# A change to a kernel

A Trainium2 kernel in raw Bass. Each change is traced through the code before it is run; then its result is given, and at the end why.

## The inputs

From the reference program:

~~~python
D_MODEL = 1024
BATCH = 1
SEQ = 512
DEPTH = 1
CHUNK = 64
N_HEADS = D_MODEL // 128
HEAD_DIM = 64
ATT_W = N_HEADS * HEAD_DIM
Q_BLOCK = 128
CONV_C = D_MODEL // 2
CONV_K = 31
PEER_HEADS = 8
PEER_DK = 128
PEER_DHALF = PEER_DK // 2
N_KEYS = 128
N_EXPERTS = N_KEYS * N_KEYS
PEER_TOPK = 16
PEER_BLOCK = 128
ALPHA = (2.0 * DEPTH) ** 0.25
BETA = (8.0 * DEPTH) ** -0.25
LN_EPS = 1e-5
SPLIT_SIZES = (ATT_W, ATT_W, ATT_W, N_HEADS, CONV_C, CONV_C, D_MODEL, D_MODEL)
IN_WIDTH = int(sum(SPLIT_SIZES))
kernel_name = "hybrid_fox_conformer_peer_block"
_drawn_inputs = setup_inputs
def setup_inputs(seed: int = 0) -> dict:
    key = jax.random.key(seed)
    ks = jax.random.split(key, 24)
    f32 = jnp.float32
    nrm = lambda k, shp: jax.random.normal(k, shp, f32)
    L, D = DEPTH, D_MODEL
    return {
        "x": nrm(ks[0], (BATCH, SEQ, D)),
        "c": nrm(ks[1], (BATCH, D)),
        "w_mod": nrm(ks[2], (L, D, 6 * D)) * (0.5 * D ** -0.5),
        "b_mod": nrm(ks[3], (L, 6 * D)) * 0.02,
        "w_in": nrm(ks[4], (L, D, IN_WIDTH)) * D ** -0.5,
        "b_f": jax.random.uniform(ks[5], (L, N_HEADS), f32, 1.0, 5.0),
        "conv_w": nrm(ks[6], (L, CONV_K, CONV_C)) * CONV_K ** -0.5,
        "conv_b": nrm(ks[7], (L, CONV_C)) * 0.02,
        "conv_ln_g": 1.0 + 0.02 * nrm(ks[8], (L, CONV_C)),
        "conv_ln_b": 0.02 * nrm(ks[9], (L, CONV_C)),
        "w_attn_out": nrm(ks[10], (L, ATT_W, D)) * (ATT_W ** -0.5 * BETA),
        "w_conv_out": nrm(ks[11], (L, CONV_C, D)) * (CONV_C ** -0.5 * BETA),
        "w_out": nrm(ks[12], (L, D, D)) * (D ** -0.5 * BETA),
        "ln1_g": 1.0 + 0.02 * nrm(ks[13], (L, D)),
        "ln1_b": 0.02 * nrm(ks[14], (L, D)),
        "peer_wq": nrm(ks[15], (L, D, PEER_HEADS * PEER_DK)) * D ** -0.5,
        "peer_sub_keys": nrm(ks[16], (L, 2, N_KEYS, PEER_DHALF)) * PEER_DHALF ** -0.5,
        "peer_u": nrm(ks[17], (L, N_EXPERTS, D)) * D ** -0.5,
        "peer_v": nrm(ks[18], (L, N_EXPERTS, D)) * BETA,
        "ln2_g": 1.0 + 0.02 * nrm(ks[19], (L, D)),
        "ln2_b": 0.02 * nrm(ks[20], (L, D)),
    }
def setup_inputs(seed=0):
    import zlib
    import numpy as np
    out = dict(_drawn_inputs(seed))
    spreads = {}
    factors = {'conv_b': 3.061, 'conv_ln_g': 3.967, 'conv_ln_b': 4.261, 'ln2_g': 2.835, 'ln2_b': 2.949}
    for name, (base, spread) in spreads.items():
        noise = np.random.default_rng([zlib.crc32(name.encode()), seed]).standard_normal(out[name].shape)
        drawn = base * np.exp(spread * noise) if base else spread * noise
        out[name] = __import__('jax').numpy.asarray(drawn.astype(out[name].dtype))
    for name, factor in factors.items():
        out[name] = (out[name] * factor).astype(out[name].dtype)
    return out
~~~

## The kernel

This version passes the check below. Parts that the changes do not touch are left out, as marked.

~~~python
from contextlib import ExitStack
import concourse.bass as bass
from concourse import mybir
F32 = mybir.dt.float32
F32R = mybir.dt.float32r
I32 = mybir.dt.int32
U32 = mybir.dt.uint32
ALU = mybir.AluOpType
ACT = mybir.ActivationFunctionType
AX = mybir.AxisListType.X
P = 128
D = 1024
T = 512
KD = D // P
TT = T // P
HEADS = 8
DH = 64
# ... lines 18 to 23 left out
NK = 128
# ... lines 25 to 29 left out
HALF = D // 2
Q0, K0, F0, V0, C0, G0 = 0, 4, 8, 9, 13, 21
Y0, O0, W0, NBLK = 37, 45, 53, 61
RAW = 4
SPL = 3
STREAM = [("mod", 0), ("mod", 8), ("mod", 1), ("mod", 9), ("w", 0), ("mod", 2), ("w", 1), ("mod", 10), ("w", 2)]
# ... lines 36 to 43 left out
NCAND = sum(na * nb for _, na, nb in RECTS)
CH = NK
GR = 8
TD = TT - 1
TN = TD * P
TB = 32
NTB = TN // TB
TOK = 4
WIDE = 8
NBT = P // TOK
NG = CH // GR
# ... lines 55 to 71 stand in the diff
        base = (nc.sbuf_base + 31) // 32 * 32
        def sb(name, shape, dt, kb):
            return nc.alloc_sbuf_tensor_at(name, shape, dt, offset=base + int(kb * KB))
        def sem(name):
            return ctx.enter_context(nc.semaphore(name))
        bank = [ctx.enter_context(nc.psum_tensor(f"bank{i}", [P, 512], F32)) for i in range(8)]
        act_hi = sb("act_hi", [P, KD, T], F32R, 0)
        act_lo = sb("act_lo", [P, KD, T], F32R, 16)
        raw = sb("raw", [P, RAW, D], F32, 32)
        whi = sb("whi", [P, SPL, D], F32R, 48)
        wlo = sb("wlo", [P, SPL, D], F32R, 60)
        whi0 = sb("whi0", [P, D], F32R, 141)
        wlo0 = sb("wlo0", [P, D], F32R, 145)
        xres = sb("xres", [P, TT, D], F32, 72)
# ... lines 86 to 95 left out
        rows1 = sb("rows1", [P, 3, D], F32, 120)
# ... lines 97 to 100 left out
        xn = sb("xn", [P, TT, D], F32, 149)
# ... lines 102 to 104 left out
        cs = sb("cs", [P, D], F32, 197)
# ... lines 106 to 108 left out
        gelz = sb("gelz", [P, PS, TN], F32, 88)
        x2s = sb("x2s", [P, D], F32, 100)
        sc2 = sb("sc2", [P, 2 * PH, NK], F32, 112)
        stage = sb("stage", [P, 2, NK, TB], F32, 120)
        eq = sb("eq", [P, 2, TOPK, NCAND], F32, 192)
# ... lines 114 to 136 stand in the diff
        def small(name, shape, dt):
            n = 4
            for s in shape[1:]:
                n *= s
# ... lines 141 to 143 left out
        ident = small("ident", [P, P], F32)
# ... lines 145 to 155 left out
        idxN = small("idxN", [P, SLOTS], I32)
        idxT = small("idxT", [P, P], I32)
        own_g = small("own_g", [P, SLOTS], F32)
        own_a = small("own_a", [P, SLOTS], F32)
        assert cur[0] <= nc.sbuf_usable_end - base, cur[0]
# ... lines 161 to 168 left out
        sel = sb("sel", [P, 2, PH, TOPK], F32, 109.5)
        gsum = sb("gsum", [P, 2, PH], F32, 110.5)
        selI = sb("selI", [P, 2, P], I32, 111)
        cand = sb("cand", [P, PH, NCAND], F32, 184)
# ... lines 173 to 179 stand in the diff
        c_in = sem("c_in")
        raw_in = [sem(f"raw_in{i}") for i in range(RAW)]
        raw_free = sem("raw_free")
# ... lines 183 to 257 left out
        gel_out = [sem(f"gel_out{i}") for i in range(2)]
        back_in = [sem(f"back_in{i}") for i in range(3)]
        ug_in = [sem(f"ug_in{i}") for i in range(RING)]
        dot_r = sem("dot_r")
        own_gel = sem("own_gel")
        own_w = sem("own_w")
        wT_mm = sem("wT_mm")
        wz_r = sem("wz_r")
        vg_in = [sem(f"vg_in{i}") for i in range(RING)]
        quad_mm = sem("quad_mm")
        u_in = [sem(f"u_in{i}") for i in range(RAW)]
# ... lines 269 to 271 left out
        u_mm = sem("u_mm")
        gel_r = sem("gel_r")
        w_mul = sem("w_mul")
        w_hi = sem("w_hi")
        w_lo = sem("w_lo")
        v_in = [sem(f"v_in{i}") for i in range(VR)]
# ... lines 278 to 282 left out
        pv_add = sem("pv_add")
# ... lines 284 to 286 left out
        class Chain:
            def __init__(self, eng, s):
                self.eng, self.s, self.n = eng, s, 0
            def link(self, ins):
                self.n += 1
                ins.then_inc(self.s, 1)
                self.eng.wait_ge(self.s, self.n)
        def need(eng, s, value):
            if value > 0:
                eng.wait_ge(s, value)
        def v_slot(n, last):
            if last and 8 <= n < 12:
                return vhi2[:, n - 8, :], vlo2[:, n - 8, :]
            return vhi[:, n % VR, :], vlo[:, n % VR, :]
        def v_before(n, last):
            if last and n >= 8:
                return n - 8 if n >= 12 else None
            return n - VR
# ... lines 305 to 311 stand in the diff
        by_act = [n for n in TILES if n not in by_dve]
        def z_wait(pe, n):
            last = [m for m in TILES if m < n and z_bank[m] == z_bank[n]]
# ... lines 315 to 323 left out
        S_AT = (0, PRE_S, 2 * PRE_S, 3 * PRE_S + PRE_L)
        def on_pool(c):
            return any(c - c0 - 2 in SEARCHING for c0 in S_AT)
        def low_before(c):
            theirs = sum(on_pool(i) for i in range(c))
# ... lines 329 to 331 left out
        def _(sp):
            sp.dma_start(cs[:], cb.broadcast_to([P, D])).then_inc(c_in, 16)
            for s in range(RAW):
                sp.dma_start(raw[:, s, :], w_modt[STREAM[s][1]]).then_inc(raw_in[s], 16)
                sp.dma_start(xres[:, s, :], x[s * P:(s + 1) * P, :]).then_inc(x_in[s], 16)
            for dst, src in ((bmod[:], b_modc), (bf[:], b_fc), (convw[:], conv_wc), (convv[:], conv_vec)):
                sp.dma_start(dst, src).then_inc(small_in, 16)
            def stream(s):
                kind, n = STREAM[s]
                if s >= RAW:
                    sp.wait_ge(raw_free, s - RAW + 1)
                sp.dma_start(raw[:, s % RAW, :], w_modt[n] if kind == "mod" else wblk[n]).then_inc(raw_in[s % RAW], 16)
            s_f = AT_STREAM[("w", C0 + 2)]
            for s in range(RAW, s_f):
                stream(s)
            sp.wait_ge(f_ready, 1)
            for h in range(HEADS):
                sp.dma_start(qa[DH:DH + 1, h, :], frow[h:h + 1, 0, :]).then_inc(aug_in, 16)
                sp.dma_start(ka[DH + 1:DH + 2, h, :], frow[h:h + 1, 1, :]).then_inc(aug_in, 16)
            for s in range(s_f, len(STREAM)):
                stream(s)
            sp.wait_ge(const_r, 2)
            for side in range(2):
                sp.dma_start(keys[side * DH:(side + 1) * DH, side * NK:(side + 1) * NK],
                             keys_t[side]).then_inc(small_in, 16)
            def load_u(c):
                vector, pool_own = low_before(c - RAW + 1)
                need(sp, u_lo, vector)
# ... lines 360 to 366 stand in the diff
            sp.wait_ge(raw_free, len(STREAM))
# ... lines 368 to 420 stand in the diff
            for k in range(GR):
                load_v(NG - 1, k, 1)
            for i, t in enumerate((TD, 0, 1)):
                sp.wait_ge(y_p, i + 1)
                r = (t + 1) % TT * P
                sp.dma_start(out[r:r + P, :], xfin[:, t, :]).then_inc(y_out, 16)
            for half in range(2):
                sp.wait_ge(y_r, half + 1)
                cut = slice(half * HALF, (half + 1) * HALF)
                sp.dma_start(out[TD * P:TT * P, cut], xfin[:, TD - 1, cut]).then_inc(y_out, 16)
            sp.wait_ge(y_out, 16 * (TT + 1))
        @block.gpsimd
        def _(pool):
            ch = Chain(pool, pch)
            ch.link(nc.gpsimd.memset(ident[:], 0.0))
            ch.link(nc.gpsimd.affine_select(out=ident[:], in_=ident[:], compare_op=ALU.not_equal, fill=1.0,
# ... lines 437 to 461 left out
            for i in range(2):
                pool.dma_start(rows1[:, 1 + i, :], rows[i:i + 1].broadcast_to([P, D])).then_inc(row_in, 16)
# ... lines 464 to 482 left out
            def low_u(c):
                pool.wait_ge(u_hi, c + 1)
                nc.gpsimd.tensor_tensor(wlo[:, c % SPL, :], raw[:, c % RAW, :], whi[:, c % SPL, :].bitcast(F32),
                                        ALU.subtract).then_inc(u_lo_pool, 1)
# ... lines 487 to 509 left out
            for n in range(P):
                tok = n % 4 * QUAD + n // 4
                if n < RING:
                    pool.wait_ge(dot_r, SLOTS - RING + n + 1)
# ... lines 514 to 519 left out
            for i, t in enumerate((TD, 0, 1)):
                pool.wait_ge(xa_r, 6 + i + 1)
                nc.gpsimd.tensor_tensor(xfin[:, t, :], acc[:, t, :], rows2[:, 2, :], ALU.add).then_inc(y_p, 1)
        @block.scalar
        def _(act):
            ch = Chain(act, ach)
            def hi(n):
                s = AT_STREAM[("w", n)]
                act.wait_ge(raw_in[s % RAW], 16 * (s // RAW + 1))
                need(act, blk_mm, n - SPL + 1 if n > SPL else 0)
                nc.scalar.activation(w_parts(n)[0][:, :], raw[:, s % RAW, :], ACT.Copy).then_inc(blk_hi, 1)
# ... lines 531 to 533 left out
            def modulated(sh, sc, first, biased):
                for kd in range(KD):
                    act.wait_ge(mod_r, biased + (kd if first == 0 else 0) + 1)
                    act.wait_ge(xT_mm, first + kd + 1)
# ... lines 538 to 540 left out
                    act.wait_ge(u_raw, first + kd + 1)
# ... lines 542 to 556 left out
            for n in range(G0):
                if n > 1:
                    hi(n + 2)
                if n < F0:
                    act.wait_ge(blk_mm, n + 1)
                    dst = qa if n < K0 else ka
                    for r in range(2):
                        ins = nc.scalar.activation(dst[0:DH, 2 * (n % 4) + r, :],
                                                   bank[z_bank[n]][r * DH:(r + 1) * DH, :], ACT.Copy,
                                                   scale=DH ** -0.5 if n < K0 else 1.0)
                    ins.then_inc(z_act, 1)
# ... lines 568 to 650 left out
            for half in range(2):
                root(3 + half, slice(2 * half, 2 * half + 2))
# ... lines 653 to 656 left out
            for n in range(W0, NBLK):
# ... lines 658 to 661 left out
                if n == W0:
                    act.wait_ge(xs_mm, 1)
                    for half in range(2):
                        nc.scalar.activation(x2s[:, half * HALF:(half + 1) * HALF], bank[2 + half][:, :],
                                             ACT.Copy).then_inc(xs_r, 1)
            def part_u(c):
                act.wait_ge(u_in[c % RAW], 16 * (c // RAW + 1))
                need(act, u_mm, c - SPL + 1)
                nc.scalar.activation(whi[:, c % SPL, :], raw[:, c % RAW, :], ACT.Copy).then_inc(u_hi, 1)
# ... lines 671 to 677 stand in the diff
                if c:
                    gelu(c - 1)
                if c + 2 < CH:
                    part_u(c + 2)
            def gates(t, b):
                n = NBT * (t - 1) + b
                blk, t0 = n // (TB // TOK), b % (TB // TOK) * TOK
# ... lines 685 to 691 left out
                if t0 == TB - TOK:
                    act.wait_ge(gt_sb, n + 1)
                    act.dma_start(gates_dram[blk], stage[:, s]).then_inc(stage_out[s], 16)
# ... lines 695 to 707 stand in the diff
            selecting(0, 0)
            c0 = PRE_S
            for t in range(1, TT):
                selecting(t, c0)
                c0 += PRE_S
                if t > 1:
                    laying(t - 1, c0)
                    c0 += PRE_L
            laying(TT - 1, c0)
            def part_w(c, k):
                act.wait_ge(w_mul, c + 1)
                nc.scalar.activation(eh[:, k, :], wf[:, k % 2, :], ACT.Copy).then_inc(w_hi, 1)
            def part_v(g, n, last=False):
                act.wait_ge(v_in[n % VR], 16 * (4 * g + n // VR + 1))
                before = v_before(n, last)
                if before is not None:
                    need(act, v_mm, 16 * g + before + 1)
# ... lines 725 to 731 stand in the diff
                if j >= 4:
# ... lines 733 to 747 stand in the diff
                    elif not last:
                        part_v(g + 1, k - 5)
                    if k and not last:
                        part_w(GR * g + GR + k - 1, k - 1)
            for k in range(4, GR - 1):
                part_w(k, k)
            for g in range(NG):
                group(g, g == NG - 1)
            for i, t in enumerate((TD, 0, 1, 2)):
                root(5 + i, slice(t, t + 1))
                if i < 3:
                    act.wait_ge(scale_r, 5 + i)
                    nc.scalar.activation(acc[:, t, :], acc[:, t, :], ACT.Copy,
                                         scale=sq[:, 2, t:t + 1]).then_inc(xa_r, 1)
        @block.vector
        def _(dve):
# ... lines 764 to 766 left out
            def until(n):
                while done[0] <= AT_STREAM[("w", n)]:
                    entry()
            def entry():
                s = done[0]
                kind, n = STREAM[s]
                dve.wait_ge(raw_in[s % RAW], 16 * (s // RAW + 1))
                if kind == "mod":
# ... lines 775 to 985 left out
            def gate_bank(t, half):
                cut = slice(half * HALF, (half + 1) * HALF)
# ... lines 988 to 992 left out
            def plus_x(t, half):
                cut = slice(half * HALF, (half + 1) * HALF)
# ... lines 995 to 1041 left out
            def low_u(c):
                if on_pool(c):
                    return
                dve.wait_ge(u_hi, c + 1)
                nc.vector.tensor_tensor(wlo[:, c % SPL, :], raw[:, c % RAW, :],
                                        whi[:, c % SPL, :].bitcast(F32), ALU.subtract).then_inc(u_lo, 1)
            def dot(j):
                dve.wait_ge(ug_in[j % RING], 16 * (j // RING + 1))
                nc.vector.scalar_tensor_tensor(out=ring[:, j % RING, :], in0=ring[:, j % RING, :], scalar=1.0,
                                               in1=x2s[:], op0=ALU.mult, op1=ALU.mult,
                                               accum_out=own_a[:, j:j + 1]).then_inc(dot_r, 1)
            dots = iter(range(SLOTS))
# ... lines 1054 to 1077 left out
            def select(t, c0):
                split = [0]
                def ahead():
                    if split[0] < PRE_S:
                        low_u(c0 + split[0] + 2)
                        for _ in range(DOT_S[split[0]] if t else 0):
                            dot(next(dots))
                        split[0] += 1
                ahead()
                dve.wait_ge(sc_mm, t + 1)
                best([bank[4 + h // 2][:, (h % 2) * 256 + s * NK:(h % 2) * 256 + (s + 1) * NK] for h, s in both],
                     [sv[:, h, s, :] for h, s in both], [si[:, h, s, :] for h, s in both],
                     [sc2[:, 2 * h + s, :] for h, s in both], ahead, sc_read)
                link(nc.vector.tensor_copy(sif[:], si[:]))
                link(nc.vector.tensor_scalar(sif[:, :, 0, :], sif[:, :, 0, :], float(NK), None, ALU.mult))
                for src, dst in ((sv, cand), (sif, ecand)):
                    off = 0
                    for a, na, nb in RECTS:
                        shape = [P, PH, na, nb]
                        last = nc.vector.tensor_tensor(
                            dst[:, :, off:off + na * nb].rearrange("p h (a b) -> p h a b", b=nb),
                            src[:, :, 0, a:a + na].unsqueeze(3).broadcast_to(shape),
# ... lines 1100 to 1110 stand in the diff
                nc.vector.tensor_tensor(cv[:], cv[:], gsum[:, 1, :].unsqueeze(2).broadcast_to([P, PH, TOPK]),
                                        ALU.subtract).then_inc(gate_sub, 1)
                def compare(h):
                    shape = [P, TOPK, NCAND]
                    nc.vector.tensor_tensor(eq[:, h % 2], posf[:, h, :].unsqueeze(2).broadcast_to(shape),
                                            iota[:, 0:NCAND].unsqueeze(1).broadcast_to(shape),
                                            ALU.is_equal).then_inc(eq_r, 1)
                def numbered(h):
                    dve.wait_ge(eq_r, 8 * t + (h + 1))
                    nc.vector.tensor_tensor(eq[:, h % 2], eq[:, h % 2],
                                            ecand[:, h, :].unsqueeze(1).broadcast_to([P, TOPK, NCAND]),
# ... lines 1122 to 1125 left out
                for h in heads:
                    ahead()
# ... lines 1128 to 1156 left out
            def one_hots(t, o):
                shape = [P, WIDE, NK]
                n = P // WIDE * (t - 1) + o
                need(dve, gt_mm, 2 * n - 2)
                row = one[o % 2]
                part = slice(o * WIDE, (o + 1) * WIDE)
                keys_of = iota[:].unsqueeze(1).broadcast_to(shape)
                link(nc.vector.tensor_tensor(row[:, 1], selT[:, 0, part].unsqueeze(2).broadcast_to(shape), keys_of,
                                             ALU.is_equal))
                nc.vector.tensor_tensor(row[:, 0], selT[:, 1, part].unsqueeze(2).broadcast_to(shape), keys_of,
                                        ALU.is_equal)
                nc.vector.tensor_tensor(row[:, 1], row[:, 1], selT[:, 2, part].unsqueeze(2).broadcast_to(shape),
                                        ALU.mult).then_inc(one_r, 1)
            def laying(t, c0):
                one_hots(t, 0)
# ... lines 1172 to 1179 stand in the diff
            transposed(0)
            dve.wait_ge(xs_r, 2)
            c0 = PRE_S
            for t in range(1, TT):
                select(t, c0)
                c0 += PRE_S
                if t > 1:
                    laying(t - 1, c0)
                    c0 += PRE_L
# ... lines 1189 to 1203 stand in the diff
                                        ALU.subtract).then_inc(w_lo, 1)
            def low_v(g, n, last=False):
                dve.wait_ge(v_hi, 16 * g + n + 1)
                hi_slot, lo_slot = v_slot(n, last)
                nc.vector.tensor_tensor(lo_slot, vraw[:, n % VR, :], hi_slot.bitcast(F32),
                                        ALU.subtract).then_inc(v_lo, 1)
            def wait_sum(g, half, t):
                if t < TD - 1 or (g == NG - 1 and half == 1):
                    dve.wait_ge(pv_mm, 2 * (TD - 1) * g + (TD - 1) * half + t + 1)
                else:
                    dve.wait_ge(v_mm, 16 * g + GR * half + GR)
            def add(g, half, first):
                for t in range(TD):
# ... lines 1217 to 1223 stand in the diff
                        nc.vector.tensor_tensor(dst, dst, src, ALU.add).then_inc(pv_add, 1)
            def residual(t, half):
                cut = slice(half * HALF, (half + 1) * HALF)
                dve.wait_ge(pv_add, 2 * TD * (NG - 1))
                link(nc.vector.tensor_tensor(acc[:, t, cut], acc[:, t, cut], rows2[:, 0, cut], ALU.mult))
                return nc.vector.scalar_tensor_tensor(out=xfin[:, t, cut], in0=xfin[:, t, cut], scalar=ALPHA,
                                                      in1=acc[:, t, cut], op0=ALU.mult, op1=ALU.add)
# ... lines 1231 to 1237 stand in the diff
                dve.wait_ge(pv_add, 2 * TD * (NG - 1) + TD * half + t + 1)
                link(nc.vector.tensor_tensor(xfin[:, t, cut], xfin[:, t, cut], acc[:, t, cut], ALU.add))
                return bn(xfin, t, half)
            def own_rows(half):
                cut = slice(half * HALF, (half + 1) * HALF)
                link(nc.vector.tensor_tensor(acc[:, TD, cut], bank[6 + half][:, :], rows2[:, 0, cut], ALU.mult))
                link(nc.vector.scalar_tensor_tensor(out=xfin[:, TD, cut], in0=xfin[:, TD, cut], scalar=ALPHA,
                                                    in1=acc[:, TD, cut], op0=ALU.mult, op1=ALU.add))
                return bn(xfin, TD, half)
            def group(g, first=False, last=False):
                for k in range(GR):
                    if k == 0:
                        if first is not True:
                            add(g - 1, 1, first == "second")
                            low_w(g, GR - 2)
                        weigh(g, GR - 1)
                        low_w(g, GR - 1)
                    if last and k == 0:
                        dve.wait_ge(w_mul, CH)
                        diagonals(dg2, 40)
                    if last and k == 3:
                        gate_row(rows2[:, 0, :], 0, 2)
                        dve.wait_ge(x1_in, 32)
                        dve.wait_ge(g_row, 2)
                    if last and k > 2:
                        if k < 3 + TD:
                            link(residual(k - 3, 0))
# ... lines 1265 to 1275 stand in the diff
                else:
                    add(g, 0, first is True)
                for k in range(GR):
                    if k + 11 < 16:
                        low_v(g, k + 11, last)
                    elif not last:
                        low_v(g + 1, k - 5)
                    if k and not last:
# ... lines 1284 to 1301 stand in the diff
                        if t > 1:
                            link(residual(t, 1))
                    dve.wait_ge(quad_mm, QUAD)
# ... lines 1305 to 1313 stand in the diff
                if j >= 4:
                    weigh(0, j - 4)
                    low_w(0, j - 4)
                if j >= 5:
                    low_v(0, j - 5)
            for k in range(4, GR - 1):
                weigh(0, k)
                low_w(0, k)
            for g in range(NG):
                group(g, (True, "second", False)[min(g, 2)], g == NG - 1)
            dve.wait_ge(fin_in, 32)
            for t in range(TD):
                last_gated(t, 1)
                scales(last_sum(t, 1), 6 + t, shift=t < TD - 1, ts=slice(t, t + 1),
                       meanwhile=lambda: centred(acc, xfin, rows2, t))
            for half in range(2):
                finished(xfin, acc, rows2, TD - 1, slice(half * HALF, (half + 1) * HALF)).then_inc(y_r, 1)
        @block.tensor
        def _(pe):
            mm = nc.tensor.matmul
            def three(o, wh, wl, mh, ml, start, stop):
                mm(o, wh, mh, start=start, stop=False)
                mm(o, wh, ml, start=False, stop=False)
                return mm(o, wl, mh, start=False, stop=stop)
# ... lines 1338 to 1441 left out
            def branch_block(n, j, src_hi, src_lo, first):
                low_ready(n)
                for r in range(2):
                    for k in range(AT):
                        pe.wait_ge(part_lo, first + k + 1)
# ... lines 1447 to 1500 left out
            def first_product(c, kds=range(KD)):
                if kds[0] == 0:
                    if on_pool(c):
                        pe.wait_ge(u_lo_pool, low_before(c + 1)[1])
                    else:
                        pe.wait_ge(u_lo, low_before(c + 1)[0])
                    need(pe, gel_r, c - 1)
                for kd in kds:
                    w = slice(kd * P, (kd + 1) * P)
                    last = three(bank[c % 2][:, 0:TN], whi[:, c % SPL, w], wlo[:, c % SPL, w],
                                 act_hi[:, kd, P:T], act_lo[:, kd, P:T], kd == 0, kd == KD - 1)
                if kds[-1] == KD - 1:
                    last.then_inc(u_mm, 1)
# ... lines 1514 to 1519 left out
            def sel_T(t):
                pe.wait_ge(sel_r, t + 1)
                pe.wait_ge(xs_r, 2)
                need(pe, selT_sb, t)
                need(pe, gt_sb, NBT * (t - 1))
                for r in range(2):
                    if t or r == 0:
                        last = nc.tensor.transpose(bank[2][:, r * P:(r + 1) * P],
                                                   sel[:, r, :, :].rearrange("p h k -> p (h k)"), ident[:])
                last.then_inc(selT_mm, 1)
            def token_gates(t, b):
                n = NBT * (t - 1) + b
                pe.wait_ge(one_r, n // 2 + 1)
                need(pe, gt_sb, n - 1)
# ... lines 1534 to 1541 left out
            def selecting(t, c0):
                for j in range(PRE_S):
                    first_product(c0 + j)
                    if j == PRE_S // 2 and t + 1 < TT:
                        retrieval_scores(t + 1)
# ... lines 1547 to 1553 stand in the diff
            c0 = PRE_S
            for t in range(1, TT):
                selecting(t, c0)
                c0 += PRE_S
                if t > 1:
                    laying(t - 1, c0)
# ... lines 1560 to 1579 stand in the diff
                last.then_inc(v_mm, 1)
# ... lines 1581 to 1586 stand in the diff
                for half in range(2):
                    for j in range(4):
                        last = mm(bank[6 + half][j * QUAD:(j + 1) * QUAD, :], wz[:, j * QUAD + i, :],
                                  ring[:, (4 * i + j) % RING, half * HALF:(half + 1) * HALF],
# ... lines 1591 to 1613 stand in the diff
            g = NG - 1
            pe.wait_ge(g_row, 2)
            for t in range(TD):
                c = slice(t * P, (t + 1) * P)
                pe.wait_ge(pv_add, 2 * TD * (g - 1) + TD + t + 1)
                for k in range(GR):
# ... lines 1620 to 1626 stand in the diff
    import concourse.bacc as _bacc
    from concourse import mybir as _mybir
    from concourse.bass_utils import run_bass_kernel_spmd as _run
    a = {k: np.asarray(v) for k, v in inputs.items()}
    def tiles(w):
        return w.reshape(KD, P, -1, P).transpose(2, 1, 0, 3).reshape(-1, P, D)
    def branch(w):
        return w.reshape(AT, P, 4, 2, P).transpose(2, 1, 3, 0, 4).reshape(4, P, D)
# ... lines 1635 to 1638 left out
    wv = w_in[:, o[2]:o[3]].reshape(4, 2, P, AW).transpose(0, 2, 1, 3).reshape(4, P, D)
    pairs = np.stack([tiles(w_in[:, ca:cbc]), tiles(w_in[:, cbc:gates])], 1).reshape(2 * CT, P, D)
    branches = np.concatenate([branch(a["w_attn_out"][0]), branch(a["w_conv_out"][0])])
    w_out = a["w_out"][0].reshape(4, 2, P, 2, HALF).transpose(3, 0, 2, 1, 4).reshape(8, P, D)
# ... lines 1643 to 1645 left out
    arrays = {
# ... lines 1647 to 1649 left out
        "w_modt": a["w_mod"][0].T.reshape(MODT, P, D),
# ... lines 1651 to 1670 left out
~~~

## The check

Each version is built for the chip and then run in the instruction-level simulator with its race detector on. The run must end, and the outputs must be finite and agree with the reference within bounds. A version can fail by a data race, a semaphore race, a deadlock, NaN or inf, wrong values, a read of memory that it has not written, or a refusal by the build. The simulator fills memory that was never written with NaN and refuses most reads of bytes that still belong to an earlier tile. The race detector takes semaphore waits and drains, with what follows from them, as order. Queue order serves between TensorE's matmuls and transposes, except in the row-tile case below; on another engine it does not order a compute instruction's write after an earlier compute instruction's read, whatever the distance. It also counts as data races, when nothing orders them, two engines on one PSUM bank and 32-partition quadrant, reads included; two matmuls from different row tiles of one tiling mode into one bank and quadrant; and two Pool instructions in which different Q7 cores both read or both write the same 16 partitions, the cores being counted from each operand's start partition. A wait on an engine's compute instruction covers its earlier compute instructions. Most reads of SBUF or PSUM bytes last written under another tensor's name are refused, padding included.

## Change 1, to the kernel above

~~~diff
--- before.py
+++ after.py
@@ -55,17 +55,20 @@
 SLOTS = PH * TOPK
 RING = 8
 QUAD = 32
-PRE_S, PRE_L, FILL = 18, 16, 8
-assert TT * PRE_S + TD * PRE_L + FILL == CH
+PRE_S, PRE_L, FILL = 14, 8, 8
+SPILL = TT * PRE_S + TD * PRE_L
+BESIDE = (CH - SPILL) // GR
+PRE = SPILL + FILL
 PS = 8
 VR = 4
-DOT_S = (0,) * 6 + (1, 1, 0, 0) + (2, 2, 2, 2, 2, 2, 1, 1)
-DOT_G = 8
-DOT_GROUPS = 3
-SEARCHING = (0, 1, 2, 3, 4, 5, 8, 9)
-W_GROUP = DOT_GROUPS
+DOT_S = (0,) * 8 + (1, 0, 1, 0, 1, 1)
+DOT_F = (2, 2, 2, 2, 1, 1, 1, 1)
+DOT_G = 2
+SEARCHING = (0, 1, 2, 3, 4, 5, 7)
+W_GROUP = BESIDE - 2
 V_GROUP = W_GROUP + 1
-assert len(DOT_S) == PRE_S and TD * (sum(DOT_S) + PRE_L) + FILL + DOT_G * DOT_GROUPS == SLOTS
+assert len(DOT_S) == PRE_S and len(DOT_F) == FILL
+assert TD * (sum(DOT_S) + PRE_L) + sum(DOT_F) + DOT_G * GR * V_GROUP == SLOTS
 def build(nc, x, cb, b_modc, w_modt, wblk, b_fc, conv_wc, conv_vec, keys_t, u_t, u_tab, v_tab, rows, out):
     with ExitStack() as ctx:
         KB = 1024
@@ -114,23 +117,23 @@
         selT = sb("selT", [P, 3, P], F32, 199)
         one = [sb(f"one{i}", [P, 2, WIDE, NK], F32, kb) for i, kb in enumerate((184, 112))]
         ring = sb("ring", [P, RING, D], F32, 152)
-        acc = sb("acc", [P, TT, D], F32, 0)
-        wz = sb("wz", [P, P, QUAD], F32, 12)
-        wT = sb("wT", [P, P], F32, 28)
+        acc = sb("acc", [P, TT, D], F32, 184)
+        gring = sb("gring", [P, 2, NTB, 4, TB], F32, 72)
+        wf = sb("wf", [P, 2, TN], F32, 84)
+        vhi = sb("vhi", [P, VR, HALF], F32R, 104)
+        vlo = sb("vlo", [P, VR, HALF], F32R, 112)
+        eh = sb("eh", [P, GR, TN], F32R, 120)
+        el = sb("el", [P, GR, TN], F32R, 132)
+        vraw = sb("vraw", [P, VR, HALF], F32, 144)
+        eye = sb("eye", [P, QUAD, QUAD], F32, 0)
+        gback = sb("gback", [P, 3, 2, TN], F32, 4)
+        wT = sb("wT", [P, P], F32, 13)
+        wz = sb("wz", [P, P, QUAD], F32, 16)
         xfin = sb("xfin", [P, TT, D], F32, 32)
         rows2 = sb("rows2", [P, 3, D], F32, 48)
         dg2 = sb("dg2", [P, KD, P], F32, 60)
         vhi2 = sb("vhi2", [P, VR, HALF], F32R, 64)
-        gring = sb("gring", [P, 2, NTB, 4, TB], F32, 72)
-        wf = sb("wf", [P, 2, TN], F32, 84)
         vlo2 = sb("vlo2", [P, VR, HALF], F32R, 88)
-        eye = sb("eye", [P, QUAD, QUAD], F32, 96)
-        vlo = sb("vlo", [P, VR, HALF], F32R, 112)
-        eh = sb("eh", [P, GR, TN], F32R, 120)
-        el = sb("el", [P, GR, TN], F32R, 132)
-        vraw = sb("vraw", [P, VR, HALF], F32, 144)
-        vhi = sb("vhi", [P, VR, HALF], F32R, 184)
-        gback = sb("gback", [P, 3, 2, TN], F32, 192)
         outg = sb("outg", [P, TT, D], F32, 149)
         dg1 = sb("dg1", [P, KD, P], F32, 189)
         cur = [201 * KB]
@@ -173,7 +176,7 @@
         cand2 = sb("cand2", [P, PH, NCAND], F32, 186)
         ecand = sb("ecand", [P, PH, NCAND], F32, 188)
         gates_dram = nc.dram_tensor("gates_by_key", [NTB, P, NK, TB], F32, kind="Internal").ap()
-        gel_dram = nc.dram_tensor("gelu_ahead", [CH // 4, P, 4, TN], F32, kind="Internal").ap()
+        gel_dram = nc.dram_tensor("gelu_ahead", [SPILL // 4, P, 4, TN], F32, kind="Internal").ap()
         x1_dram = nc.dram_tensor("x_after_first", [TT, P, D], F32, kind="Internal").ap()
         small_in = sem("small_in")
         x_in = [sem(f"x_in{t}") for t in range(TT)]
@@ -305,7 +308,12 @@
         def w_parts(n):
             return (whi0, wlo0) if n == 0 else (whi[:, n % SPL, :], wlo[:, n % SPL, :])
         Y_BANK = (0, 2, 6, 4)
-        PV_BANK = ((2, 3, 4), (0, 1, 5))
+        def pv_bank(g, half, t):
+            if half == 0:
+                return bank[2 + t]
+            return bank[(5, 6, 7)[t] if g < V_GROUP else (0, 1, 5)[t]]
+        def chunk(n):
+            return (n + SPILL) % CH
         TILES = list(range(V0)) + list(range(C0, Y0))
         z_bank = {n: (n % 3 if n < V0 else (n - C0) % 4 if n < G0 else (n - G0) % 3) for n in TILES}
         by_dve = [n for n in TILES if n == F0 or (C0 <= n < G0 and (n - C0) % 2 == 0)]
@@ -360,7 +368,7 @@
                 need(sp, u_lo_pool, pool_own)
                 sp.dma_start(raw[:, c % RAW, :], u_t[c]).then_inc(u_in[c % RAW], 16)
             def load_v(g, k, half):
-                n, c = half * GR + k, GR * g + k
+                n, c = half * GR + k, chunk(GR * g + k)
                 need(sp, v_lo, 16 * g + n - VR + 1)
                 src = v_half[c, half]
                 sp.dma_start(vraw[:, n % VR, :], src).then_inc(v_in[n % VR], 16)
@@ -368,53 +376,57 @@
             def store_gel(m):
                 sp.wait_ge(gel_r, 4 * m + 4)
                 sp.dma_start(gel_dram[m], gelz[:, m % 2 * 4:m % 2 * 4 + 4, :]).then_inc(gel_out[m % 2], 16)
-            for c in range(CH):
+            for c in range(PRE):
                 load_u(c)
-                if c % 4 == 3 and c > 3:
+                if c % 4 == 3 and 0 < c // 4 <= SPILL // 4:
                     store_gel(c // 4 - 1)
             def load_g(q):
                 need(sp, w_mul, 4 * q - 4)
-                sp.dma_start(gring[:, q % 2], gates_dram[:, :, 4 * q:4 * q + 4, :].rearrange("b p i t -> p b i t")
+                c = chunk(4 * q)
+                sp.dma_start(gring[:, q % 2], gates_dram[:, :, c:c + 4, :].rearrange("b p i t -> p b i t")
                              ).then_inc(g_in[q % 2], 16)
             def load_back(pr):
-                m = pr // 2
-                need(sp, w_mul, 2 * pr - 4)
+                m = chunk(2 * pr) // 4
+                sp.wait_ge(u_mm, CH)
+                sp.wait_ge(w_mul, 2 * pr - 4)
                 sp.wait_ge(gel_out[m % 2], 16 * (m // 2 + 1))
                 sp.dma_start(gback[:, pr % 3], gel_dram[m, :, 2 * (pr % 2):2 * (pr % 2) + 2, :]
                              ).then_inc(back_in[pr % 3], 16)
             for i in range(2):
                 sp.wait_ge(stage_out[i], 16 * (NTB // 2))
-            for i in range(3):
-                load_back(i)
             for i in range(2):
                 load_g(i)
             for k in range(VR):
                 load_v(0, k, 0)
-            store_gel(CH // 4 - 1)
-            def group(g):
+            for c in range(PRE, PRE + RAW):
+                load_u(c)
+            def first_half(g):
                 for k in range(GR):
                     if g > 0 or k >= VR:
                         load_v(g, k, 0)
-                    pr = (GR * g + k) // 2 - 1
-                    if k % 2 == 0 and 3 <= pr + 3 < CH // 2 and pr >= 0:
-                        load_back(pr + 3)
-                    if k % 4 == 0 and pr > 0 and pr // 2 + 2 < CH // 4:
-                        load_g(pr // 2 + 2)
+                    pr = (GR * g + k) // 2 + 2
+                    if k % 2 == 0 and BESIDE * GR // 2 <= pr < CH // 2:
+                        load_back(pr)
+                    if k % 4 == 0 and 2 < pr // 2 + 1 < CH // 4 and pr > 3:
+                        load_g(pr // 2 + 1)
+            def second_half(g):
+                c = PRE + RAW + GR * g
+                for j in range(3):
+                    if c + j < CH:
+                        load_u(c + j)
                 for k in range(GR):
                     load_v(g, k, 1)
+                    if k + 3 < GR and c + k + 3 < CH:
+                        load_u(c + k + 3)
             for g in range(NG - 2):
-                group(g)
+                first_half(g)
+                second_half(g)
             sp.wait_ge(x1_out, 16)
             sp.dma_start(xfin[:, 0:TD, :], x1_dram[1:TT].rearrange("t p d -> p t d")).then_inc(x1_in, 16)
             sp.dma_start(xfin[:, TD, :], x1_dram[0]).then_inc(x1_in, 16)
-            group(NG - 2)
-            for k in range(GR):
-                load_v(NG - 1, k, 0)
-                pr = (CH - GR + k) // 2 - 1
-                if k % 2 == 0 and pr + 3 < CH // 2:
-                    load_back(pr + 3)
-                if k == 0:
-                    load_g(CH // 4 - 1)
+            first_half(NG - 2)
+            second_half(NG - 2)
+            first_half(NG - 1)
             sp.wait_ge(w_mul, CH)
             for i in range(2):
                 sp.dma_start(rows2[:, 1 + i, :], rows[2 + i:3 + i].broadcast_to([P, D])).then_inc(fin_in, 16)
@@ -671,7 +683,9 @@
             def gelu(c):
                 m = c // 4
                 act.wait_ge(u_mm, c + 1)
-                if c % 4 == 0 and m > 1:
+                if c >= PRE:
+                    act.wait_ge(w_mul, c - PRE + 1)
+                elif c % 4 == 0 and m > 1:
                     act.wait_ge(gel_out[m % 2], 16 * (m // 2))
                 nc.scalar.activation(gelz[:, c % PS, :], bank[c % 2][:, 0:TN], ACT.Gelu_apprx_tanh).then_inc(gel_r, 1)
             def ahead(c):
@@ -695,13 +709,13 @@
             def selecting(t, c0):
                 for j in range(PRE_S):
                     ahead(c0 + j)
-                    if j == 12:
+                    if j == 9:
                         act.wait_ge(gate_sub, t + 1)
                         nc.scalar.activation(sel[:, 1, :, :], cv[:], ACT.Exp).then_inc(gate_exp, 1)
             def laying(t, c0):
                 for b in range(NBT):
-                    if b % 2 == 0:
-                        ahead(c0 + b // 2)
+                    if b % 4 == 0:
+                        ahead(c0 + b // 4)
                     gates(t, b)
             part_u(0)
             part_u(1)
@@ -725,7 +739,7 @@
                 hi_slot, _ = v_slot(n, last)
                 nc.scalar.activation(hi_slot, vraw[:, n % VR, :], ACT.Copy).then_inc(v_hi, 1)
             for j in range(FILL):
-                ahead(CH - FILL + j)
+                ahead(SPILL + j)
                 if j == 4:
                     for i in range(2):
                         act.wait_ge(stage_out[i], 16 * (NTB // 2))
@@ -733,15 +747,22 @@
                     part_w(j - 4, j - 4)
                 if j >= 5:
                     part_v(0, j - 5)
-            gelu(CH - 1)
+            gelu(PRE - 1)
             def group(g, last=False):
                 for k in range(GR):
                     if k == 0:
                         part_w(GR * g + GR - 1, GR - 1)
+                    c = PRE + GR * g + k
+                    if k and c < CH:
+                        gelu(c - 1)
+                    if c + 2 < CH:
+                        part_u(c + 2)
                     part_v(g, k + 3, last)
-                    if g == W_GROUP and k == 0:
-                        act.wait_ge(dot_r, SLOTS)
-                        nc.scalar.activation(own_a[:], own_a[:], ACT.Gelu_apprx_tanh).then_inc(own_gel, 1)
+                if PRE + GR * g < CH:
+                    gelu(PRE + GR * g + GR - 1)
+                if g == W_GROUP:
+                    act.wait_ge(dot_r, SLOTS)
+                    nc.scalar.activation(own_a[:], own_a[:], ACT.Gelu_apprx_tanh).then_inc(own_gel, 1)
                 for k in range(GR):
                     if k + 11 < 16:
                         part_v(g, k + 11, last)
@@ -1100,11 +1121,11 @@
                             src[:, :, 1, 0:nb].unsqueeze(2).broadcast_to(shape), ALU.add)
                         off += na * nb
                 link(last)
-                while split[0] < 8:
+                while split[0] < 7:
                     ahead()
                 best([cand[:, h, :] for h in heads], [cv[:, h, :] for h in heads],
                      [pos[:, h, :] for h in heads], [cand2[:, h, :] for h in heads], lambda: None)
-                while split[0] < 10:
+                while split[0] < 8:
                     ahead()
                 nc.vector.tensor_copy(posf[:], pos[:])
                 link(nc.vector.tensor_copy(gsum[:, 1, :], cv[:, :, 0]))
@@ -1172,8 +1193,9 @@
                 for o in range(P // WIDE):
                     if o + 1 < P // WIDE:
                         one_hots(t, o + 1)
-                    low_u(c0 + o + 2)
-                    dot(next(dots))
+                    if o % 2 == 1:
+                        low_u(c0 + o // 2 + 2)
+                        dot(next(dots))
             low_u(0)
             low_u(1)
             select(0, 0)
@@ -1189,15 +1211,20 @@
                 transposed(t)
             laying(TT - 1, c0)
             def weigh(g, k):
-                c = GR * g + k
-                q, pr = c // 4, c // 2
-                dve.wait_ge(back_in[pr % 3], 16 * (pr // 3 + 1))
+                n = GR * g + k
+                c, q, pr = chunk(n), n // 4, n // 2
+                if g < BESIDE:
+                    dve.wait_ge(gel_r, c + 1)
+                    src = gelz[:, c % PS, :]
+                else:
+                    dve.wait_ge(back_in[pr % 3], 16 * ((pr - BESIDE * GR // 2) // 3 + 1))
+                    src = gback[:, pr % 3, c % 2, :]
                 dve.wait_ge(g_in[q % 2], 16 * (q // 2 + 1))
                 need(dve, v_mm, 16 * g + k - 7)
-                need(dve, w_lo, c - 1)
+                need(dve, w_lo, n - 1)
                 nc.vector.tensor_tensor(wf[:, k % 2, :].rearrange("p (b t) -> p b t", t=TB),
-                                        gback[:, pr % 3, c % 2, :].rearrange("p (b t) -> p b t", t=TB),
-                                        gring[:, q % 2, :, c % 4, :], ALU.mult).then_inc(w_mul, 1)
+                                        src.rearrange("p (b t) -> p b t", t=TB),
+                                        gring[:, q % 2, :, n % 4, :], ALU.mult).then_inc(w_mul, 1)
             def low_w(g, k):
                 dve.wait_ge(w_hi, GR * g + k + 1)
                 nc.vector.tensor_tensor(el[:, k, :], wf[:, k % 2, :], eh[:, k, :].bitcast(F32),
@@ -1217,7 +1244,7 @@
                     wait_sum(g, half, t)
                     need(dve, pv_add, 2 * TD * g + TD * half + t - 2 * TD + 1)
                     dst = acc[:, t, half * HALF:(half + 1) * HALF]
-                    src = bank[PV_BANK[half][t]][:, :]
+                    src = pv_bank(g, half, t)[:, :]
                     if first:
                         nc.vector.tensor_copy(dst, src).then_inc(pv_add, 1)
                     else:
@@ -1231,7 +1258,7 @@
             def last_gated(t, half):
                 cut = slice(half * HALF, (half + 1) * HALF)
                 wait_sum(NG - 1, half, t)
-                nc.vector.tensor_tensor(acc[:, t, cut], bank[PV_BANK[half][t]][:, :], rows2[:, 0, cut],
+                nc.vector.tensor_tensor(acc[:, t, cut], pv_bank(NG - 1, half, t)[:, :], rows2[:, 0, cut],
                                         ALU.mult).then_inc(pv_add, 1)
             def last_sum(t, half):
                 cut = slice(half * HALF, (half + 1) * HALF)
@@ -1265,11 +1292,11 @@
                         if k in (3, 7):
                             link(residual(k // 4, 1))
                     low_v(g, k + 3, last)
-                    if g < DOT_GROUPS:
-                        dot(next(dots))
-                    if g == W_GROUP and k == 3:
-                        dve.wait_ge(own_gel, 1)
-                        nc.vector.tensor_tensor(own_a[:], own_a[:], own_g[:], ALU.mult).then_inc(own_w, 1)
+                    if PRE + GR * g + k + 2 < CH:
+                        low_u(PRE + GR * g + k + 2)
+                    if g < V_GROUP:
+                        for _ in range(DOT_G):
+                            dot(next(dots))
                 if last:
                     for t in range(TD):
                         last_gated(t, 0)
@@ -1284,18 +1311,23 @@
                         weigh(g + 1, k - 1)
                         if k < GR - 1:
                             low_w(g + 1, k - 1)
-                    if g == W_GROUP and k == 0:
-                        for i in range(2):
-                            dve.wait_ge(gel_out[i], 16 * (CH // 8))
+                    if g == W_GROUP and k == 1:
+                        dve.wait_ge(own_gel, 1)
+                        nc.vector.tensor_tensor(own_a[:], own_a[:], own_g[:], ALU.mult).then_inc(own_w, 1)
+                    if g == W_GROUP and k == 4:
+                        dve.wait_ge(u_mm, CH)
                         nc.vector.tensor_tensor(eye[:], iota[:, 0:QUAD].unsqueeze(2).broadcast_to([P, QUAD, QUAD]),
                                                 iota[:, 0:QUAD].unsqueeze(1).broadcast_to([P, QUAD, QUAD]),
                                                 ALU.is_equal)
+                    if g == W_GROUP and k == 5:
                         dve.wait_ge(wT_mm, 1)
-                        link(nc.vector.tensor_copy(wT[:], bank[6][:, 0:P]))
-                    if g == W_GROUP and k in (1, 3, 5, 7):
-                        part = slice(k // 2 * QUAD, (k // 2 + 1) * QUAD)
-                        nc.vector.tensor_tensor(wz[:, part, :], wT[:, part].unsqueeze(2).broadcast_to([P, QUAD, QUAD]),
-                                                eye[:], ALU.mult).then_inc(wz_r, 1)
+                        link(nc.vector.tensor_copy(wT[:], bank[0][:, 0:P]))
+                    if g == W_GROUP and k > 5:
+                        for i in (2 * k - 12, 2 * k - 11):
+                            part = slice(i * QUAD, (i + 1) * QUAD)
+                            nc.vector.tensor_tensor(wz[:, part, :],
+                                                    wT[:, part].unsqueeze(2).broadcast_to([P, QUAD, QUAD]),
+                                                    eye[:], ALU.mult).then_inc(wz_r, 1)
                 if last:
                     for t in range(TD):
                         last_sum(t, 0)
@@ -1305,9 +1337,9 @@
                     own_rows(0)
                     scales(own_rows(1), 5, ts=slice(TD, TT), meanwhile=lambda: centred(acc, xfin, rows2, TD))
             for j in range(FILL):
-                if CH - FILL + j + 2 < CH:
-                    low_u(CH - FILL + j + 2)
-                dot(next(dots))
+                low_u(SPILL + j + 2)
+                for _ in range(DOT_F[j]):
+                    dot(next(dots))
                 if j == 4:
                     for i in range(2):
                         dve.wait_ge(stage_out[i], 16 * (NTB // 2))
@@ -1547,7 +1579,7 @@
             def laying(t, c0):
                 for b in range(NBT):
                     token_gates(t, b)
-                    first_product(c0 + b // 2, range(b % 2 * 4, b % 2 * 4 + 4))
+                    first_product(c0 + b // 4, range(b % 4 * 2, b % 4 * 2 + 2))
             retrieval_scores(0)
             selecting(0, 0)
             sel_T(0)
@@ -1560,20 +1592,18 @@
                     c0 += PRE_L
                 sel_T(t)
             laying(TT - 1, c0)
-            for c in range(CH - FILL, CH):
+            for c in range(SPILL, PRE):
                 first_product(c)
             pe.wait_ge(gt_sb, NBT * TD)
             def second_product(g, k, half):
                 n = half * GR + k
                 pe.wait_ge(v_lo, 16 * g + n + 1)
                 pe.wait_ge(w_lo, GR * g + k + 1)
-                if g == 0 and k == 0 and half == 1:
-                    pe.wait_ge(gel_r, CH)
                 for t in range(TD):
                     if k == 0:
                         need(pe, pv_add, 2 * TD * (g - 1) + TD * half + t + 1)
                     c = slice(t * P, (t + 1) * P)
-                    last = three(bank[PV_BANK[half][t]][:, :], eh[:, k, c], el[:, k, c], vhi[:, n % VR, :], vlo[:, n % VR, :],
+                    last = three(pv_bank(g, half, t)[:, :], eh[:, k, c], el[:, k, c], vhi[:, n % VR, :], vlo[:, n % VR, :],
                                  k == 0, k == GR - 1)
                     if k == GR - 1 and t < TD - 1:
                         last.then_inc(pv_mm, 1)
@@ -1581,6 +1611,7 @@
             def quad(i):
                 if i == 0:
                     pe.wait_ge(wz_r, 4)
+                    pe.wait_ge(pv_add, 2 * TD * V_GROUP)
                 for j in range(4):
                     n = 4 * i + j
                     pe.wait_ge(vg_in[n % RING], 16 * (n // RING + 1))
@@ -1591,23 +1622,29 @@
                                   start=i == 0, stop=i == QUAD - 1)
                 last.then_inc(quad_mm, 1)
             def beside(g, half, k):
-                if k in ((3, 7), (4,))[half]:
-                    i = 3 * (g - V_GROUP) + 2 * half + k // 4 % 2 * (1 - half)
-                    if 0 <= i < QUAD:
+                r = g - V_GROUP
+                four = 0 <= r < 2
+                first = 4 * r if r < 2 else 8 + 3 * (r - 2)
+                if 0 <= r and (k in (3, 7) if half == 0 or four else k == 4):
+                    i = first + 2 * half + (k == 7)
+                    if i < QUAD:
                         quad(i)
             def group(g, last=False):
                 for k in range(GR):
+                    if PRE + GR * g + k < CH:
+                        first_product(PRE + GR * g + k)
                     second_product(g, k, 0)
                     if last and k == 2:
                         pe.wait_ge(pv_add, 2 * TD * g)
                         gate_row(dg2, 0, 2)
-                    if g == W_GROUP and k == 6:
-                        pe.wait_ge(own_w, 1)
-                        nc.tensor.transpose(bank[6][:, 0:P], own_a[:], ident[:]).then_inc(wT_mm, 1)
                     beside(g, 0, k)
                 if not last:
                     for k in range(GR):
                         second_product(g, k, 1)
+                        if g == W_GROUP and k == 3:
+                            pe.wait_ge(own_w, 1)
+                            pe.wait_ge(gel_r, CH)
+                            nc.tensor.transpose(bank[0][:, 0:P], own_a[:], ident[:]).then_inc(wT_mm, 1)
                         beside(g, 1, k)
             for g in range(NG):
                 group(g, g == NG - 1)
@@ -1620,7 +1657,7 @@
                     if t == 0:
                         pe.wait_ge(v_lo, 16 * g + GR + k + 1)
                     h, l = v_slot(GR + k, True)
-                    ins = three(bank[PV_BANK[1][t]][:, :], eh[:, k, c], el[:, k, c], h, l, k == 0, k == GR - 1)
+                    ins = three(pv_bank(g, 1, t)[:, :], eh[:, k, c], el[:, k, c], h, l, k == 0, k == GR - 1)
                 ins.then_inc(pv_mm, 1)
 def kernel(**inputs):
     import numpy as np
~~~

### Trace

1. The diff, hunk by hunk.
 - Constants: PRE_S and PRE_L change; SPILL, BESIDE, PRE and DOT_F are new.
 - SBUF map: acc, vhi, eye, gback, wT and wz move.
 - gel_dram shrinks to SPILL//4 blocks.
 - `pv_bank` replaces PV_BANK, and `chunk` rotates the order of the keys.
 - SP: the u loads split into PRE chunks plus loads beside the groups; load_g, load_back and their call sites are rewritten (g_in, back_in, w_mul).
 - ACT: gelu waits w_mul for c >= PRE, and groups carry part_u and gelu.
 - DVE: SEARCHING counts, laying, weigh, low_u, dots, eye/wT/wz.
 - PE: laying slices, second_product banks, quad, beside, the own_a transpose in bank 0.

2. Constants. SPILL = 4*14 + 3*8 = 80, BESIDE = 48//8 = 6, PRE = 88, W_GROUP = 4, V_GROUP = 5. DOT_S has 14 entries with sum 4, DOT_F has 8 with sum 12. The assert is 3*(4+8) + 12 + 2*8*5 = 128 = SLOTS, so it holds. chunk(0) = 80, chunk(47) = 127, chunk(48) = 0.

3. SBUF map in KiB. eye 0–4, gback 4–13 (3*2*384*4 = 9216 bytes), wT 13–13.5, wz 16–32. These lie over act_hi and act_lo, which PE reads until u_mm = 128; load_back has `sp.wait_ge(u_mm, CH)` and the eye write has `dve.wait_ge(u_mm, CH)`. vhi 104–112 lies over sel, gsum and selI. Does ACT write vhi too early? part_v starts at j = 5, after ACT waits stage_out at j = 4, and the last stage follows the one-hots and sel_T(3). acc 184–200 lies over cand, one[0], eq and selT; DVE waits the same stage_out before add. Those suspicions close.

4. gelz slots. For c = 88, slot 0 was chunk 80, weighed as n = 0; gelu waits w_mul >= 1, which is exact. For c = 80, m = 20, it waits gel_out[0] >= 160, and stores m = 0, 2, ..., 18 give ten increments. SP stores m = 0..19, since `0 < c // 4 <= SPILL // 4` at c%4 == 3. Exact.

5. u stream beside group 0. DVE wants low_u(90 + k) for k = 0..7, that is chunks 90–97, while SP has loaded 0–91 before first_half(0). Can DVE starve? first_half(0) loads v n = 4..7, needing v_lo up to 4, which low_v(0,3) at k = 0 supplies. second_half(0) then loads u 92–94, then v n = 8 (v_lo 5, at k = 1), u 95, v n = 9 (v_lo 6, k = 2), u 96, v n = 10 (v_lo 7, k = 3), u 97. Each arrives before DVE's k = 5, 6, 7 ask for it, so no cycle lies here. Between them in first_half(0) sits a load_g, taken next.

6. The gates ring, run by hand. Two loads come first: `for i in range(2): load_g(i)`, so g_in[0] = 16 (q = 0) and g_in[1] = 16 (q = 1). In first_half, `pr = (GR * g + k) // 2 + 2` and the call is guarded by `if k % 4 == 0 and 2 < pr // 2 + 1 < CH // 4 and pr > 3`, loading `pr // 2 + 1`.
 - g = 0, k = 0: pr = 2, candidate q = 2. `2 < 2` is false, and pr > 3 is false as well. Nothing is loaded.
 - g = 0, k = 4: pr = 4, q = 3. Loaded, needing w_mul >= 8.
 - g = 1, k = 0: pr = 6, q = 4. Loaded, needing w_mul >= 12.
 - g = 1, k = 4: pr = 8, q = 5, needing w_mul >= 16.
 - g = 15, k = 0: pr = 62, q = 32, excluded.
 So q = 2 has no load anywhere in the printed SP stream, whose whole group section stands in the diff. For comparison, the old code had pr = n//2 - 1 and q = pr//2 + 2, which gave q = 2 at n = 4.

7. Who waits for q = 2? weigh(1, 0) has n = 8, q = 2 and waits `g_in[q % 2]` for 16*(2//2 + 1) = 32 on g_in[0]. g_in[0] stands at 16. Its next increment comes from load_g(4), behind `need(sp, w_mul, 4 * q - 4)` = 12. Could w_mul reach 12? Weighs n = 0..7 use q = 0 and 1 and bring w_mul to 8: n = 0..6 ahead of the groups, n = 7 at group 0, k = 0. That satisfies load_g(3), which raises only g_in[1]. n = 8 is next in DVE's order and is itself the blocked one, so w_mul stays at 8.

8. Does execution get that far? weigh(1, 0) is called in group 0's second half at k = 1. add(0, 0, True) precedes it and needs PE's half-0 products, which need v_lo, w_lo and first_product(88..95). ACT's gelu(95) at the half's end needs w_mul >= 8 and u_mm 96, both reachable. weigh's wait ahead of the one on g_in, gel_r >= 89, is met too. Nothing printed stops earlier.

9. Remaining places, briefly. load_back(24) comes at g = 5, k = 4 and waits w_mul 44; slot reuse pr - 3 ends at weigh 2*pr - 5, so the bound is exact. Half 1 uses banks 5, 6, 7 through group 4, then 0, 1, 5, while quads take 6 and 7 after pv_add reaches 30. The wT transpose in bank 0 waits gel_r >= 128, so the last gelu read of that bank is done. eye and wT are ordered before wz by the `link` on the wT copy.

10. Weighing. The arithmetic, the moved buffers and the bank split hold up where traced. The unloaded q = 2 block does not depend on timing: SP waits w_mul >= 12 before load_g(4), and DVE waits g_in[0] >= 32 before the ninth weigh. ACT and PE then run out of work behind them. The forecast is a hang in group 0's second half, on every schedule.

Verdict before the run: it deadlocks (chance of passing: 3 in 100).

### Result

The version deadlocked.

~~~text
DeadlockException: Deadlock detected!
simulate(): machine quiescent with 6 timeline(s) still parked — deadlock:
  Core 0: DVE waits for SP, SP waits for DVE.
  Core 0: DVE is stuck at I-7843 (EventSemaphore, just before kernel.py:1225): g_in0 (Sem233) is 16 and must be >= 32. SP I-752 (DMACopy, kernel.py:386) would add 16, but SP is stuck at it; 13 more instructions would add to it.
  Core 0: SP is stuck at I-752 (DMACopy, kernel.py:386): w_mul (Sem223) is 8 and must be >= 12. DVE I-7844 (TensorTensor, kernel.py:1225) would add 1, but comes 1 instruction after I-7843, where DVE is stuck; 119 more instructions would add to it.
  Core 0: PE is stuck at I-15075 (EventSemaphore, just before kernel.py:1367): v_lo (Sem231) is 13 and must be >= 14. DVE I-7848 (TensorTensor, kernel.py:1235) would add 1, but comes 3 instructions after I-7843, where DVE is stuck; 242 more instructions would add to it.
  Core 0: PL is stuck at I-2054 (RegisterMove, just before kernel.py:492): dot_r (Sem200) is 64 and must be >= 65. DVE I-7919 (TensorScalarPtr, kernel.py:1071) would add 1, but comes 42 instructions after I-7843, where DVE is stuck; 63 more instructions would add to it.
  Core 0: ACT is stuck at I-4167 (Activation, kernel.py:733): w_mul (Sem223) is 8 and must be >= 9. DVE I-7844 (TensorTensor, kernel.py:1225) would add 1, but comes 1 instruction after I-7843, where DVE is stuck; 119 more instructions would add to it.
~~~

## Trying a fix

Steps 6 and 7 already found this: DVE I-7843 needs g_in0 at 32 and SP I-752, which is load_g(3), needs w_mul at 12. Both lower bounds in load_g's guard exclude q = 2; dropping them restores that load. load_back's guard starts correctly at 24.

~~~diff
--- before.py
+++ after.py
@@ -408,5 +408,5 @@
                     if k % 2 == 0 and BESIDE * GR // 2 <= pr < CH // 2:
                         load_back(pr)
-                    if k % 4 == 0 and 2 < pr // 2 + 1 < CH // 4 and pr > 3:
+                    if k % 4 == 0 and pr // 2 + 1 < CH // 4:
                         load_g(pr // 2 + 1)
             def second_half(g):
~~~

The guard now loads q = 2 to 31 once each. load_g(2) waits w_mul >= 4, which the weighs at j = 4 to 7 supply before the groups, and ring slot 0 is then free. Later loads also find their weighs ahead of any need for the SP stream. The remaining risk is a fault hidden in later groups: the quads, the reused banks or the gback loads. Their printed counts close, so passing is likely. Chance of passing: 80 in 100.

The patched version passed the check.

The run confirms the forecast: the patched version ends with values within bounds in the simulator; it was not run on a chip. The patch cures the fault and gives up no part of the change; the printed lines show no other guard to mend. One reading in the try is wrong: "SP I-752, which is load_g(3), needs w_mul at 12". By `need(sp, w_mul, 4 * q - 4)`, 12 belongs to `load_g(4)`; `load_g(3)` needs 8.

## Why change 1 failed

The deciding rule comes from the code's own counts: a consumer's semaphore target is reachable only if each load that it counts is issued without needing that consumer first. Before the change, the guard `pr > 0` first let a load through at n = 4, with `pr // 2 + 2` equal to 2, so the sequence continued directly from the two preloads. A chip would hang too: the Trainium skill's page on hangs lists unsatisfiable semaphore waits as a cause.

The trace in hindsight. Step 6 decided the case by running the guard at n = 0 and n = 4, and step 7 turned the skipped block into the closed wait between SP and DVE; the message confirms both. Step 8's claim that nothing stops earlier is borne out: v_lo 13 and dot_r 64 (48 + 16) place DVE in group 0's second half at k = 1. Step 5's concern about the u stream is settled for group 0's first half. Step 3's closing on the stages rested partly on left-out lines. The later group accesses in step 9 were not reached by the failing run; the patched version's pass supports them in the simulator.

To carry over. When a prefetch index and its guard are rewritten, list every block actually loaded from the preloads through the first trips, and match each consumer's semaphore target to those loads.
